# A change to a kernel

A Trainium2 kernel in raw Bass. Each change is traced through the code before it is run; then its result is given, and at the end why.

## The inputs

From the reference program:

~~~python
D_MODEL = 2048
BATCH = 1
SEQ = 1024
DEPTH = 2
DEC_BATCH = 8
DEC_SEQ = 1
PAST_LEN = 8192
PAGE_SIZE = 128
N_A_LAYERS = DEPTH // 2
N_B_LAYERS = DEPTH - N_A_LAYERS
LRU_WIDTH = D_MODEL
LRU_BLOCKS = 8
LRU_BLOCK_W = LRU_WIDTH // LRU_BLOCKS
CONV_W = 4
LRU_C = 8.0
HEAD_DIM = 64
N_Q_HEADS = D_MODEL // HEAD_DIM
N_KV_HEADS = 8
GROUP = N_Q_HEADS // N_KV_HEADS
ATT_WIDTH = N_Q_HEADS * HEAD_DIM
KV_WIDTH = N_KV_HEADS * HEAD_DIM
WINDOW = 128
BLOCK = WINDOW
N_BUCKETS = 32
MAX_DISTANCE = 128
RMS_EPS = 1e-6
NEG_INF = -1e30
kernel_name = "yoco_rglru_swa_sink_decoder_step"
_drawn_inputs = setup_inputs
def setup_inputs(seed: int = 0) -> dict:
    key = jax.random.key(seed)
    ks = jax.random.split(key, 32)
    def nrm(k, shape, scale):
        return jax.random.normal(k, shape, jnp.float32) * scale
    win_rows = min(WINDOW, PAST_LEN)
    u = jax.random.uniform(ks[10], (N_A_LAYERS, LRU_WIDTH), jnp.float32, 0.9, 0.999)
    s = u ** (1.0 / LRU_C)
    a_lambda = jnp.log(s) - jnp.log1p(-s)
    return {
        "x_prompt": nrm(ks[0], (BATCH, SEQ, D_MODEL), 1.0),
        "x_sample": nrm(ks[1], (DEC_BATCH, DEC_SEQ, D_MODEL), 1.0),
        "state_conv": nrm(ks[2], (N_A_LAYERS, DEC_BATCH, CONV_W - 1, LRU_WIDTH), 1.0),
        "state_h": nrm(ks[3], (N_A_LAYERS, DEC_BATCH, LRU_WIDTH), 0.5),
        "cache_k": nrm(ks[4], (DEC_BATCH, win_rows, N_KV_HEADS, HEAD_DIM), 1.0),
        "cache_v": nrm(ks[5], (DEC_BATCH, win_rows, N_KV_HEADS, HEAD_DIM), 1.0),
        "a_norm_pre": 1.0 + nrm(ks[6], (N_A_LAYERS, D_MODEL), 0.05),
        "a_norm_post": 1.0 + nrm(ks[7], (N_A_LAYERS, D_MODEL), 0.05),
        "a_w_in": nrm(ks[8], (N_A_LAYERS, D_MODEL, 2 * LRU_WIDTH), D_MODEL ** -0.5),
        "a_conv_w": nrm(ks[9], (N_A_LAYERS, CONV_W, LRU_WIDTH), CONV_W ** -0.5),
        "a_conv_b": nrm(ks[11], (N_A_LAYERS, LRU_WIDTH), 0.02),
        "a_w_r": nrm(ks[12], (N_A_LAYERS, LRU_BLOCKS, LRU_BLOCK_W, LRU_BLOCK_W), LRU_BLOCK_W ** -0.5),
        "a_b_r": nrm(ks[13], (N_A_LAYERS, LRU_WIDTH), 0.02),
        "a_w_i": nrm(ks[14], (N_A_LAYERS, LRU_BLOCKS, LRU_BLOCK_W, LRU_BLOCK_W), LRU_BLOCK_W ** -0.5),
        "a_b_i": nrm(ks[15], (N_A_LAYERS, LRU_WIDTH), 0.02),
        "a_lambda": a_lambda,
        "a_w_out": nrm(ks[16], (N_A_LAYERS, LRU_WIDTH, D_MODEL), LRU_WIDTH ** -0.5),
        "kv_norm": 1.0 + nrm(ks[17], (D_MODEL,), 0.05),
        "w_kv": nrm(ks[18], (D_MODEL, 2 * KV_WIDTH), D_MODEL ** -0.5),
        "b_norm_pre": 1.0 + nrm(ks[19], (N_B_LAYERS, D_MODEL), 0.05),
        "b_norm_post": 1.0 + nrm(ks[20], (N_B_LAYERS, D_MODEL), 0.05),
        "b_w_qg": nrm(ks[21], (N_B_LAYERS, D_MODEL, 2 * ATT_WIDTH), D_MODEL ** -0.5),
        "b_sinks": nrm(ks[22], (N_B_LAYERS, N_Q_HEADS), 1.0),
        "b_w_out": nrm(ks[23], (N_B_LAYERS, ATT_WIDTH, D_MODEL), ATT_WIDTH ** -0.5),
        "rel_bias_table": nrm(ks[24], (N_BUCKETS, N_Q_HEADS), 0.5),
    }
def setup_inputs(seed=0):
    import zlib
    import numpy as np
    out = dict(_drawn_inputs(seed))
    spreads = {}
    factors = {'a_b_r': 8.0, 'a_b_i': 7.35, 'b_sinks': 7.483}
    for name, (base, spread) in spreads.items():
        noise = np.random.default_rng([zlib.crc32(name.encode()), seed]).standard_normal(out[name].shape)
        drawn = base * np.exp(spread * noise) if base else spread * noise
        out[name] = __import__('jax').numpy.asarray(drawn.astype(out[name].dtype))
    for name, factor in factors.items():
        out[name] = (out[name] * factor).astype(out[name].dtype)
    return out
~~~

## The kernel

This version passes the check below. Parts that the changes do not touch are left out, as marked.

~~~python
from contextlib import ExitStack
import concourse.bass as bass
import concourse.mybir as mybir
import numpy as np
F32 = mybir.dt.float32
F32R = mybir.dt.float32r
ALU = mybir.AluOpType
ACT = mybir.ActivationFunctionType
AXX = mybir.AxisListType.X
P = 128
D = 2048
SEQ = 1024
NB = 8
NT = SEQ + NB
GROUPS = 3
TG = NT // GROUPS
KT = D // P
QK = 4
NQ = KT // QK
BLK = 128
NBLK = SEQ // BLK
HD = 64
NH = D // HD
NKV = 8
KVW = NKV * HD
CONV = 4
NBUCKET = 32
MAXDIST = 128
EPS = 1e-6
NEG = -1e30
BW = 3 * BLK
LRU_C = 8.0
TINY = 2.0 ** -113
R_GPRE, R_GPOST, R_CW, R_CB, R_BR, R_BI, R_LAM, R_GKV, R_BPRE, R_BPOST, R_SC, R_SH = 0, 1, 2, 6, 7, 8, 9, 10, 11, 12, 13, 37
NROW = R_SH + NB
NOC = 20
A_ITERS, B_ITERS = 8, 4
A_SPLITS = 4 * NQ + 2
O_ITERS = KT // 2
# ... lines 40 to 53 left out
def build(nc, t):
    ctx = ExitStack()
    with ctx:
        program(nc, t, ctx)
def program(nc, t, ctx):
    def sb(name, shape, dt=F32, where=ctx):
        return where.enter_context(nc.sbuf_tensor(name, shape, dt))
    def dram(name, shape):
        return nc.dram_tensor(name, shape, F32, kind="Internal").ap()
    def sem(name):
        return ctx.enter_context(nc.semaphore(name))
# ... lines 65 to 74 left out
    xsp = sb("xsp", [P, KT, 2, NT], F32R)
    land = xsp[:, :, :, :].bitcast(F32)
    wsp = sb("wsp", [P, NQ, 2, QK, P], F32R)
    raw = sb("raw", [P, NQ, QK, P])
    rstd = sb("rstd", [P, NT])
# ... lines 80 to 85 left out
    ones = sb("ones", [P, P])
# ... lines 87 to 92 left out
    bsm = sb("bsm", [P, NH])
# ... lines 94 to 98 left out
    dg = sb("dg", [P, 2, P], where=z)
    ohx = sb("ohx", [NBUCKET + 1, BW + P], where=z)
    tab = sb("tab", [NBUCKET + 1, 2, NH], where=z)
# ... lines 102 to 140 left out
    ps = ctx.enter_context(nc.psum_tensor("ps", [P, 8, 512], F32))
    SETS = (0, 3)
    X0, X1 = 6, 7
    S = {n: sem(n) for n in (
# ... lines 145 to 152 left out
    LAND = [S[f"land_in{i}"] for i in range(NQ)]
    RAW = [S[f"raw{i}"] for i in range(NQ)]
    O2_ORDER = (1, 2, 3, 0)
    FIN_LANDED = [96, 96, 96, 80]
    X1_SLOTS = (2, 3, 0, 1)
    G1_SLOTS = (2, 3, 2, 3)
    CREDIT = NQ
    Q_O1 = 16 * A_ITERS
    Q_B = Q_O1 + 64
    Q_O2 = Q_B + 160
    Q_END = Q_O2 + 64
    C_O1, C_B, C_O2 = Q_O1 // NQ, Q_B // NQ, Q_O2 // NQ
    W_O1 = A_SPLITS * A_ITERS
    W_B = W_O1 + 64
    W_O2 = W_B + 160
    def grp(g):
        return slice(g * TG, (g + 1) * TG)
    def hold(eng, s, v):
        eng.wait_ge(s, v)
        eng.sem_inc(S["held"], 1)
    def chunk_done(eng, c):
        eng.wait_ge(S["w_used"], c * NQ + NQ + CREDIT)
    class Chain:
        def __init__(self, eng, s, base=0, per=0, i=0):
            self.eng, self.s, self.base, self.per, self.i, self.n = eng, s, base, per, i, 0
        def step(self, op):
            op.then_inc(self.s, 1)
            self.n += 1
        def wait(self):
            self.eng.wait_ge(self.s, self.i * self.per + (self.base + self.n))
        def link(self, op):
            self.step(op)
            self.wait()
        def end(self, iters=1):
            assert not self.per or self.n == self.per, self.n
            return self.base + (self.per * iters if self.per else self.n)
    w_in = t["a_w_in"][0].rearrange("(k p) n -> p k n", p=P)
    w_r = t["a_w_r"][0].rearrange("n (k p) c -> n p k c", p=P)
    w_i = t["a_w_i"][0].rearrange("n (k p) c -> n p k c", p=P)
# ... lines 192 to 195 left out
    B_CHUNKS = [("k", 0), ("v", 0), ("q", 0), ("q", 1), ("g", 0), ("q", 2), ("g", 1), ("q", 3), ("g", 2), ("g", 3)]
    ATT_AT = [3, 4, 6, 8]
    Q_CHUNK, G_CHUNK = [2, 3, 5, 7], [4, 6, 8, 9]
    NBC = len(B_CHUNKS)
    block = ctx.enter_context(nc.Block())
    @block.sync
    def _(sp):
        sp.dma_start(ident[:], t["ident"]).then_inc(S["const_in"], 16)
        par = [(R_GPRE, t["a_norm_pre"]), (R_GPOST, t["a_norm_post"]), (R_CW, t["a_conv_w"][0]),
               (R_CB, t["a_conv_b"]), (R_BR, t["a_b_r"]), (R_BI, t["a_b_i"]), (R_LAM, t["a_lambda"]),
               (R_GKV, t["kv_norm"].rearrange("(a n) -> a n", a=1)), (R_BPRE, t["b_norm_pre"]),
               (R_BPOST, t["b_norm_post"]), (R_SC, t["state_conv"][0].rearrange("b w n -> (b w) n")),
               (R_SH, t["state_h"][0])]
        for r, src in par:
            sp.dma_start(xr[r:r + src.shape[0], 2, :], src).then_inc(S["par_in"], 16)
        sp.dma_start(ohx[:], t["onehot"]).then_inc(S["tab_in"], 16)
        sp.dma_start(tab[0:NBUCKET, 0, :], t["rel_bias_table"]).then_inc(S["tab_in"], 16)
        sp.dma_start(nsk[:], bass.AP(t["b_sinks"].tensor, 0, [[0, P], [1, NH]])).then_inc(S["tab_in"], 16)
        sp.dma_start(skp[:], t["b_sinks"]).then_inc(S["tab_in"], 16)
        xs = t["x_sample"].rearrange("b o n -> (b o) n")
        for n in range(9):
            slot = n % 3
            if n == 2:
                sp.wait_ge(S["par_turned"], 2)
            elif n > 2:
                sp.wait_ge(S["x_squared"], n - 2)
            if n < 8:
                sp.dma_start(xr[:, slot, :], t["x_prompt"][0, n * P:(n + 1) * P, :]).then_inc(S[f"x_in{slot}"], 16)
            else:
                sp.dma_start(xr[0:NB, slot, :], xs).then_inc(S[f"x_in{slot}"], 16)
        sp.dma_start(t["sample_conv"][0, :, 0:2, :], t["state_conv"][0, :, 1:3, :]).then_inc(S["state_out"], 16)
        def quarter(slot, src, split_before):
            sp.wait_ge(S["w_split"], split_before + 1 + CREDIT)
            sp.dma_start(raw[:, slot, :, :], src).then_inc(RAW[slot], 16)
        def chunk(w, col, base, order=range(NQ)):
            for j, kq in enumerate(order):
                quarter(j, w[:, kq * QK:(kq + 1) * QK, bass.ds(col, P)], base + j - NQ)
        def lands(kq, used, stored, srcs, n=QK):
            sp.wait_ge(S["w_used"], used + kq + 1 + CREDIT)
            for sm, v in stored:
                sp.wait_ge(S[sm], v)
            for half, src, cols in srcs:
                sp.dma_start(land[:, kq * QK:kq * QK + n, half, 0:cols],
                             src[kq * QK:kq * QK + n, :, 0:cols].rearrange("k p n -> p k n")).then_inc(LAND[kq], 16)
        with sp.Fori(0, A_ITERS) as i:
            b = i * A_SPLITS
            for n, off in enumerate((0, P, D)):
                for j in range(NQ):
                    quarter(j, w_in[:, j * QK:(j + 1) * QK, bass.ds(i * 256 + off, P)], b + n * NQ + j - NQ)
            for slot, w in ((0, w_r), (1, w_i)):
                sp.wait_ge(S["w_split"], b + 2 * NQ + slot + 1 + CREDIT)
                sp.dma_start(raw[:, slot, :, :].rearrange("p a b -> p (a b)").rearrange("p (k c) -> p k c", k=2),
                             w[bass.ds(i, 1)].rearrange("o p k c -> p (o k) c")).then_inc(RAW[slot], 16)
            for j, last in enumerate((10, 11, 14, 15)):
                quarter(G1_SLOTS[j], w_in[:, j * QK:(j + 1) * QK, bass.ds(i * 256 + D + P, P)], b + last)
        chunk(w_oa, 0, W_O1)
        for kq in range(NQ):
            n = QK if kq < NQ - 1 else QK - 2
            lands(kq, Q_O1 - NQ, [(f"y_out{m}", 32 * kq + 8 * n + 16) for m in range(2)], [(1, y_t, NT)], n)
        chunk(w_oa, P, W_O1 + NQ)
        with sp.Fori(1, O_ITERS) as i:
            for m in range(2):
                chunk(w_oa, i * 256 + m * P, i * 8 + m * NQ + W_O1)
        chunk(w_kv, 0, W_B)
        for kq in range(NQ):
            lands(kq, Q_B - NQ, [(f"o_out{m}", 32 * (kq + 1) + 16) for m in range(2)] + [("xt_out0", 16 * 5), ("xt_out1", 16 * 4)],
                  [(0, o_t, NT), (1, x_t, NT)])
        def group(i, first):
            b = i * 40 + W_B
            for c, (what, j) in enumerate(B_CHUNKS):
                if what == "q":
                    sp.wait_ge(S["b_used"], i * 4 + j + 1)
                    sp.dma_start(bb[:, j % 2, :, :], bias_blk[bass.ds(i * 8 + j * 2, 2)].rearrange("h q k -> q h k"))\
                        .then_inc(S[f"b_in{j % 2}"], 16)
                if first and c == 0:
                    continue
                w, off = {"k": (w_kv, i * P), "v": (w_kv, i * P + KVW), "q": (w_qg, i * 512 + j * P),
                          "g": (w_qg, i * 512 + j * P + D)}[what]
                chunk(w, off, b + c * NQ)
        sp.wait_ge(S["blk_out"], 16)
        group(0, True)
        with sp.Fori(1, B_ITERS) as i:
            group(i, False)
        chunk(w_ob, 0, W_O2, O2_ORDER)
        for n in range(4):
            sp.wait_ge(S[f"x1_out{n}"], 80)
        sp.wait_ge(S["kv_out"], 64 * B_ITERS + 64)
        sp.wait_ge(S["w_used"], Q_O2 - NQ + 1 + CREDIT)
        for cache, new, dst in ((t["cache_k"], t["sample_k"], kc), (t["cache_v"], t["sample_v"], vc)):
            cr = cache.rearrange("b r h d -> b r (h d)").rearrange("b r (c n) -> b c r n", c=4)
            nr = new.rearrange("b o h d -> b (o h d)").rearrange("b (c n) -> b c n", c=4)
            for b in range(NB):
                there = S["smp_k_in" if dst is kc else "smp_v_in"]
                sp.dma_start(dst[1:P, :, b, :], cr[b, :, 1:P, :].rearrange("c r n -> r c n")).then_inc(there, 16)
                sp.dma_start(dst[0:1, :, b, :], nr[b:b + 1]).then_inc(there, 16)
# ... lines 291 to 313 left out
    def _(pool):
        pool.sem_inc(S["w_split"], CREDIT)
        pool.memset(ones[:], 1.0).then_inc(S["ones_ready"], 1)
        def split(slot, loads, free, count, gain, k0, also=None, gained=None):
            hold(pool, RAW[slot], loads * 16)
# ... lines 319 to 322 left out
            if gain is None:
                pool.tensor_copy(hi, w).then_inc(S["w_hi"], 1)
                hold(pool, S["w_hi"], count)
                pool.tensor_tensor(lo, w, hi.bitcast(F32), ALU.subtract).then_inc(S["w_split"], 1)
                return
            for k in range(QK):
# ... lines 329 to 334 left out
            hold(pool, S["w_hi"], count)
            pool.tensor_tensor(lo, w, hi.bitcast(F32), ALU.subtract).then_inc(S["w_split"], 1)
        pool.wait_ge(S["par_turned"], 2)
        with pool.Fori(0, A_ITERS) as i:
            n = i * A_SPLITS
# ... lines 340 to 347 left out
        def out_phase(loads, qb, wb):
            with pool.Fori(0, O_ITERS) as i:
                for m in range(2):
                    for j in range(NQ):
                        split(j, i * 2 + m + 1 + loads[j], i * 8 + m * NQ + j - NQ + qb, i * 8 + m * NQ + j + 1 + wb, None, 0)
        pool.wait_ge(S["ri_done"], 12 * A_ITERS + 1)
        loads = [4 * A_ITERS, 4 * A_ITERS, 5 * A_ITERS, 5 * A_ITERS]
        out_phase(loads, Q_O1, W_O1)
        loads = [n + KT for n in loads]
        def scale_tiles(rstd_count, landed, step):
            pool.wait_ge(S["rstd_ready"], rstd_count)
            for kq in range(NQ):
                pool.wait_ge(LAND[kq], landed[kq])
                with pool.Fori(0, QK // step) as n:
                    a = land[:, bass.ds(n * step + (kq * QK + step - 1), 1), 0, :].rearrange("p o n -> p (o n)")
                    pool.tensor_tensor(a, a, rstd[:], ALU.mult).then_inc(S["x1_scaled"], 1)
        def group(i, chunks):
            for c in chunks:
                for j in range(NQ):
                    split(j, i * NBC + c + 1 + loads[j], i * 40 + c * NQ + j - NQ + Q_B, i * 40 + c * NQ + j + 1 + W_B,
                          R_GKV if c < 2 else R_BPRE, j * QK, gained=i * 40 + c * NQ + j + 1)
        group(0, [0])
        scale_tiles(2, [48] * NQ, 1)
        group(0, range(1, NBC))
        with pool.Fori(1, B_ITERS) as i:
            group(i, range(NBC))
        loads = [n + NBC * B_ITERS for n in loads]
        out_phase(loads, Q_O2, W_O2)
        scale_tiles(4, FIN_LANDED, 2)
    @block.tensor
    def _(pe):
        pe.sem_inc(S["w_used"], CREDIT)
        pe.sem_inc(S["ri_done"], 1)
        pe.wait_ge(S["const_in"], 16)
        pe.wait_ge(S["par_in"], 16 * 12)
        for k in range(KT):
            op = pe.transpose(ps[:, X0 + k // 8, (k % 8) * NROW:(k % 8 + 1) * NROW], xr[0:NROW, 2, k * P:(k + 1) * P],
                              ident[0:NROW, 0:NROW])
        op.then_inc(S["x_turned"], 1)
        for n in range(9):
            w = P if n < 8 else NB
            pe.wait_ge(S[f"x_in{n % 3}"], 16 * (n // 3 + 1))
            for j in range(NQ):
                if n >= 2:
                    pe.wait_ge(S["x_staged"], (n - 2) * NQ + j + 1)
                elif n == 1:
                    pe.wait_ge(S["par_turned"], 2)
                for k in range(QK):
                    op = pe.transpose(ps[:, 4 * (n % 2) + j, k * P:k * P + w],
                                      xr[0:w, n % 3, (j * QK + k) * P:(j * QK + k + 1) * P], ident[0:w, 0:w])
                op.then_inc(S["x_turned"], 1)
        def gemm(c, w0, which, ready, parts=None, slots=range(NQ), order=range(NQ),
                 before=None):
            b0 = SETS[which]
            pe.wait_ge(S["psum_read"], c + 1)
            for j in range(NQ):
                if before is not None:
                    before(j)
                if ready is not None:
                    pe.wait_ge(S["stage_used"], ready + (j + 1) * QK)
                pe.wait_ge(S["w_split"], w0 + j + 1 + CREDIT)
                for k in range(QK):
                    kk = order[j] * QK + k
                    for n, (wh, xh) in enumerate(((0, 0), (0, 1), (1, 0))):
                        for g in range(GROUPS):
                            op = pe.matmul(ps[:, b0 + g, 0:TG], wsp[:, slots[j], wh, k, :], xsp[:, kk, xh, grp(g)],
                                           start=(j == 0 and k == 0 and n == 0),
                                           stop=(j == NQ - 1 and k == QK - 1 and n == 2))
                    if k == QK - 1:
                        op.then_inc(S["w_used"], 1)
                    if k % 2 == 1 and parts:
                        for f in parts.get(j * 2 + k // 2, ()):
                            f()
        def tables_and_rms():
            pe.wait_ge(S["tab_ready"], 1)
            pe.wait_ge(S["tab_in"], 64)
            pe.wait_ge(S["x_staged"], 9 * NQ)
            pe.matmul(ps[0:NH, 3, 0:BW], tab[:, 0, :], ohx[:, 0:BW], start=True, stop=True)
            pe.matmul(ps[:, 4, 0:NH], ohx[:, BW:BW + P], tab[:, 1, :], start=True, stop=True).then_inc(S["bias_mm"], 1)
            pe.wait_ge(S["ones_ready"], 1)
            for n in range(9):
                w = P if n < 8 else NB
                pe.wait_ge(S["diag"], n + 1)
                pe.matmul(ps[:, (6, 7, 5)[n // 4], (n % 4) * P:(n % 4) * P + w], ones[0:w, :], dg[0:w, n % 2, 0:w],
                          start=True, stop=True).then_inc(S["diag_mm"], 1)
        def gates(i, g, m):
            if g == 0 and m == 0:
                pe.wait_ge(S["w_split"], i * A_SPLITS + 14 + CREDIT)
            if m == 0:
                pe.wait_ge(S["conv_lo"], i * 3 + g + 1)
            for gate in range(2):
                pe.wait_ge(S["r_read" if gate == 0 else "i_read"], i * 6 + g * 2 + m + 1)
                for k in range(2):
                    for n, (wh, xh) in enumerate(((0, 0), (0, 1), (1, 0))):
                        col = k * 256 + m * P
                        w = wsp[:, gate, wh].rearrange("p a b -> p (a b)")[:, col:col + P]
                        op = pe.matmul(ps[:, X0 + gate, 0:TG], w, csp[:, g % 2, xh, k, :],
                                       start=(k == 0 and n == 0), stop=(k == 1 and n == 2))
                op.then_inc(S["ri_done"], 1)
        def a_block(i, c0_parts=None):
            w0, c0 = i * A_SPLITS, i * 4
            gemm(c0, w0, 0, None, c0_parts)
            if c0_parts is not None:
                pe.wait_ge(S["rstd_ready"], 1)
            gemm(c0 + 1, w0 + 4, 1, None)
            gemm(c0 + 2, w0 + 8, 0, None)
            gemm(c0 + 3, w0 + 14, 1, None, {n: [lambda n=n: gates(i, n // 2, n % 2)] for n in range(6)}, G1_SLOTS)
        pe.wait_ge(S["x_lo"], 9)
        a_block(0, {1: [tables_and_rms]})
        with pe.Fori(1, A_ITERS) as i:
            a_block(i)
        def out_phase(c_base, w_base, ready, order):
            for m in range(2):
                gemm(m + c_base, m * NQ + w_base, m, ready, order=range(NQ) if m else order)
            with pe.Fori(1, O_ITERS) as i:
                for m in range(2):
                    gemm(i * 2 + m + c_base, i * 8 + m * NQ + w_base, m, None)
        def norm_sum(count, reads):
            pe.wait_ge(S["psum_read"], reads)
            pe.wait_ge(S["acc_ready"], count)
            for g in range(GROUPS):
                op = pe.matmul(ps[:, 5 + g, 0:TG], ones[:], acc[:, grp(g)], start=True, stop=True)
            op.then_inc(S["norm_mm"], 1)
        out_phase(C_O1, W_O1, 0, range(NQ))
        pe.wait_ge(S["psum_read"], C_B + 2)
        pe.wait_ge(S["oc_ready"], 1)
        for k in range(KT):
# ... lines 475 to 477 left out
        pe.wait_ge(S["oc_sb"], 1)
        pe.wait_ge(S["rstd_ready"], 2)
        def scores(i, j, b, bank):
            n = i * 32 + j * NBLK + b
            pe.wait_ge(S["s_read"], n + 1)
            if b == 0:
                pe.wait_ge(S["psum_read"], i * NBC + Q_CHUNK[j] + C_B + 3)
            e, lo = j // 2, max(b - 1, 0) * BLK
            for hf in range(2):
                keys, r = (k1 if hf == e else k2), slice(hf * HD, hf * HD + HD)
                op = pe.matmul(ps[:, bank + hf, (BLK if b == 0 else 0):2 * BLK], q[r, j % 2, b * BLK:(b + 1) * BLK],
                               keys[r, lo:(b + 1) * BLK], start=True, stop=True)
            op.then_inc(S["s_done"], 1)
        def turn(i, j, b):
            n = i * 32 + j * NBLK + b
            pe.wait_ge(S["p_ready"], n + 1)
            pe.wait_ge(S["pt_lo"], n + 1)
            if b == 0 and j == 0:
                pe.wait_ge(S["kv_ready"], i + 1)
                pe.wait_ge(S["v_lo"], i + 1)
            for hf in range(2):
                for kt in range(1 if b == 0 else 0, 2):
                    op = pe.transpose(ps[:, X0, (hf * 2 + kt) * P:(hf * 2 + kt + 1) * P],
                                      pp[:, b % 2, hf, kt * P:(kt + 1) * P], ident[:])
            op.then_inc(S["p_turned"], 1)
        def mix(i, j, b):
            n = i * 32 + j * NBLK + b
            pe.wait_ge(S["pt_lo"], n + 2)
            pe.wait_ge(S["o_read"], n + 1)
            first = 1 if b == 0 else 0
            for kt in range(first, 2):
                v = vn[:, b - 1 + kt, j // 2].rearrange("p v d -> p (v d)")
                for part, p in enumerate((pt[:, b % 2], ptl[:, :, :])):
                    op = pe.matmul(ps[:, X1, 0:2 * BLK], v, p[:, :, kt * P:(kt + 1) * P],
                                   start=(kt == first and part == 0), stop=(kt == 1 and part == 1))
            op.then_inc(S["o_done"], 1)
        def turn_kv(i):
            pe.wait_ge(S["psum_read"], i * NBC + C_B + 4)
            pe.wait_ge(S["pt_lo"], i * 32 + 1)
            pe.wait_ge(S["o_read"], i * 32 + 1)
            for b in range(NBLK):
                op = pe.transpose(ps[:, X0 + b // 4, (b % 4) * P:(b % 4 + 1) * P], gb[:, b * BLK:(b + 1) * BLK], ident[:])
            pe.transpose(ps[0:NB, 3, 0:P], gb[:, SEQ:NT], ident[:])
            pe.transpose(ps[:, 3, P:2 * P], k1[:, SEQ - BLK:SEQ], ident[:])
            op = pe.transpose(ps[0:NB, 3, 2 * P:3 * P], k1[:, SEQ:NT], ident[:])
            op.then_inc(S["v_turned"], 1)
        def squares(kq):
            for k in range(kq * QK, kq * QK + QK):
                pe.wait_ge(S["x1_sq"], k + 1)
                for g in range(GROUPS):
                    op = pe.matmul(ps[:, 5 + g, 0:TG], ones[:], stg[:, X1_SLOTS[k % 4], 1, grp(g)], start=(k == 0), stop=(k == KT - 1))
                op.then_inc(S["x1_sum"], 1)
        def body(i, first):
            parts = [{} for _ in range(NBC)]
            def at(slot, f):
                parts[slot // 8].setdefault(slot % 8, []).append(f)
# ... lines 534 to 544 left out
            for c in range(NBC):
                if c == 1 and first:
                    pe.wait_ge(S["rstd_ready"], 3)
                if c - 1 in ATT_AT:
                    j = ATT_AT.index(c - 1)
# ... lines 550 to 594 left out
        norm_sum(2, C_O2 + KT + 2)
        pe.wait_ge(S["rstd_ready"], 4)
        for k in range(KT):
            b0, y = SETS[k % 2], land[:, k, 0, :]
# ... lines 599 to 604 left out
    def _(act):
# ... lines 606 to 611 left out
        act.sem_inc(S["pt_lo"], 1)
        act.sem_inc(S["r_read"], 1)
        act.sem_inc(S["fin_sb"], 2)
        act.sem_inc(S["x1_sum"], 4)
        act.wait_ge(S["x_turned"], 1)
        for n in range(2):
            act.activation(prm[:, n * 8:n * 8 + 8, :].rearrange("p a b -> p (a b)"), ps[:, X0 + n, 0:8 * NROW], ACT.Copy)\
                .then_inc(S["par_turned"], 1)
        act.wait_ge(S["root_in"], 1)
        act.activation(spt[:, 1, :], spt[:, 0, :], ACT.Exp, scale=-1.0).then_inc(S["root_done"], 1)
        for n in range(9):
            w = P if n < 8 else NB
            if n >= 2:
                act.wait_ge(S["x_lo"], n - 1)
                act.wait_ge(S[f"xt_out{n % 2}"], 16 * (n // 2))
            for j in range(NQ):
                act.wait_ge(S["x_turned"], n * NQ + j + 2)
                act.activation(st[:, n % 2, j * QK:(j + 1) * QK, 0:w],
                               ps[:, 4 * (n % 2) + j, 0:QK * P].rearrange("p (k c) -> p k c", k=QK)[:, :, 0:w], ACT.Copy)\
                    .then_inc(S["x_staged"], 1)
            xt = xr[0:w, n % 3, :]
            act.activation(xt, xt, ACT.Square, accum_out=sxs[0:w, 0, n:n + 1]).then_inc(S["x_squared"], 1)
            act.wait_ge(S["x_staged"], (n + 1) * NQ)
            act.dma_start(x_t[:, :, n * P:n * P + w].rearrange("k p c -> p k c"), st[:, n % 2, :, 0:w])\
                .then_inc(S[f"xt_out{n % 2}"], 16)
        act.wait_ge(S["bias_sb"], 1)
        act.dma_start(bias_row[:, :], rstd[0:NH, 0:BW]).then_inc(S["bias_out"], 16)
        act.wait_ge(S["bias_out"], 16)
        act.dma_start(bias_blk[:, :, :], bass.AP(bias_row.tensor, BLK - 1, [[BW, NH], [-1, BLK], [1, 2 * BLK]]))\
            .then_inc(S["blk_out"], 16)
        act.wait_ge(S["root_in"], 2)
        act.activation(sxs[:, 1, 0:8], sxs[:, 0, 0:8], ACT.Sqrt).then_inc(S["root_done"], 1)
        act.activation(sxs[0:NB, 1, 8:9], sxs[0:NB, 0, 8:9], ACT.Sqrt).then_inc(S["root_done"], 1)
        def conv_hi(i, g):
            act.activation(csp[:, g % 2, 0, :, :], cv[:, :, grp(g)], ACT.Copy).then_inc(S["conv_hi"], 1)
        def gate_tanh(src, n, which):
            for g in range(GROUPS):
                act.wait_ge(S["gs_ready"], n * GROUPS + g + 1)
                act.activation(ps[:, SETS[which] + g, 0:TG], src[:, grp(g)], ACT.Tanh, scale=0.5)\
                    .then_inc(S["gt_ready"], 1)
        def restage(loaded, cols, quarters, tiles=QK):
            for kq in quarters:
                act.wait_ge(LAND[kq], loaded)
                for k in range(kq * QK, kq * QK + tiles):
                    act.activation(xsp[:, k, 0, 0:cols], land[:, k, 1, 0:cols], ACT.Copy).then_inc(S["stage_hi"], 1)
        A_STEPS = 12
        def recurrent(i, last):
# ... lines 659 to 662 left out
            gate_tanh(gs, i * 2, 0)
            for g in range(GROUPS):
                for m in range(2):
                    u0 = i * 12 + g * 4 + m * 2
                    k = i * 2 + m
                    hold(act, S["ri_done"], u0 + 2)
                    hm = h[:, m, grp(g)]
                    act.activation(hm, ps[:, X0, 0:TG], ACT.Tanh, bias=hbr[:, bass.ds(k, 1)], scale=0.5).then_inc(S["r_read"], 1)
                    hold(act, S["ri_done"], u0 + 3)
                    act.activation(ps[:, X1, 0:TG], ps[:, X1, 0:TG], ACT.Tanh, bias=hbi[:, bass.ds(k, 1)], scale=0.5)\
# ... lines 673 to 688 left out
            if last:
                restage(16, NT, (2,))
                restage(16, NT, (3,), 2)
                act.wait_ge(S["w_used"], Q_O1 + CREDIT)
                for m in range(2):
                    act.wait_ge(S["y_ready"], i * 2 + m + 1)
                    act.activation(xsp[:, KT - 2 + m, 0, :], (gs[:], g1)[m], ACT.Copy).then_inc(S["stage_hi"], 1)
                return
            for m in range(2):
# ... lines 698 to 702 left out
        def out_phase(c_base, before):
            with act.Fori(0, O_ITERS) as i:
                for m in range(2):
                    c = i * 2 + m
                    chunk_done(act, c + c_base)
                    act.wait_ge(S[f"o_out{m}"], i * 16 + 16 * O_ITERS * before + 16)
                    act.wait_ge(S["o_sq"], c + KT * before + 1)
                    for g in range(GROUPS):
                        act.activation(stg[:, m, 0, grp(g)], ps[:, SETS[m] + g, 0:TG], ACT.Copy)
                        op = act.activation(stg[:, m, 1, grp(g)], ps[:, SETS[m] + g, 0:TG], ACT.Square)
                    op.then_inc(S["psum_read"], 1)
                    act.wait_ge(S["psum_read"], c + c_base + 3)
                    act.dma_start(o_t[bass.ds(c, 1)].rearrange("o p n -> (o p) n"), stg[:, m, 0, :]).then_inc(S[f"o_out{m}"], 16)
        def root_of_norm(n):
            act.activation(warm[:, n - 1:n], ident[:, 0:1], ACT.Sqrt)
            for g in range(GROUPS):
                act.wait_ge(S["root_in"], 2 + (n - 1) * GROUPS + g + 1)
                act.activation(rstd[:, grp(g)], rstd[:, grp(g)], ACT.Sqrt).then_inc(S["root_done"], 1)
        out_phase(C_O1, 0)
        act.wait_ge(S["oc_turned"], 1)
# ... lines 723 to 731 left out
        with act.Fori(0, 4) as i:
            for s in range(4):
                k = i * 4 + s
                x1, sq = stg[:, X1_SLOTS[s], 0, :], stg[:, X1_SLOTS[s], 1, :]
                hold(act, S["x1_ready"], k + 1)
                act.activation(xsp[:, bass.ds(k, 1), 0, :].rearrange("p o n -> p (o n)"), x1, ACT.Copy).then_inc(S["stage_hi"], 1)
                act.wait_ge(S["x1_sum"], k + 1)
                act.activation(sq, x1, ACT.Square).then_inc(S["x1_sq"], 1)
# ... lines 740 to 745 left out
        def keys_values(i):
# ... lines 747 to 751 left out
            for n in range(2):
                act.activation(vn[:, n * 4:n * 4 + 4, :, 0, :], ps[:, X0 + n, :].rearrange("p (b e d) -> p b e d", e=2, d=HD), ACT.Copy)
            act.activation(kvo[:, 0, :], ps[:, X1, 3 * P:4 * P], ACT.Copy).then_inc(S["v_hi"], 1)
            act.activation(ol[HD:HD + NB, 0:P], ps[0:NB, 3, 0:P], ACT.Copy)
            act.activation(kvo[:, 1, :], ps[:, 3, P:2 * P], ACT.Copy)
            act.activation(ol[HD:HD + NB, P:2 * P], ps[0:NB, 3, 2 * P:3 * P], ACT.Copy).then_inc(S["kv_ready"], 1)
            act.wait_ge(S["kv_ready"], i + 1)
            col = bass.ds(i * P, P)
# ... lines 760 to 763 left out
        def exps(i, j, b):
            n = i * 32 + j * NBLK + b
            lo = BLK if b == 0 else 0
            act.wait_ge(S["negm"], n + 1)
            act.activation(mx[:, 3, :], mx[:, 2, :], ACT.Exp)
            for hf in range(2):
                s = pp[:, b % 2, hf, lo:2 * BLK]
                op = act.activation(s, s, ACT.Exp, bias=mx[:, 1, hf:hf + 1], accum_out=mx[:, 4, hf:hf + 1])
            op.then_inc(S["p_exp"], 1)
        def turned(i, j, b):
            n = i * 32 + j * NBLK + b
            act.wait_ge(S["p_turned"], n + 1)
            if b == 0:
                act.activation(pt[:, 0, :, BLK:2 * BLK], ps[:, X0, :].rearrange("p (h c) -> p h c", h=2)[:, :, BLK:2 * BLK], ACT.Copy)\
                    .then_inc(S["pt_ready"], 1)
            else:
                act.activation(pt[:, b % 2, :, :].rearrange("p h c -> p (h c)"), ps[:, X0, :], ACT.Copy).then_inc(S["pt_ready"], 1)
        def output_low(i, j, b):
            act.wait_ge(S["o_done"], i * 32 + j * NBLK + b + 1)
            act.activation(ol[0:HD, :], ps[HD:P, X1, 0:2 * BLK], ACT.Copy).then_inc(S["o_low"], 1)
        def store_y(i, j):
            act.wait_ge(S["y_ready"], i * 4 + j + 1 + 2 * A_ITERS)
            act.dma_start(y_t[bass.ds(i * 4 + j, 1), :, 0:SEQ].rearrange("o p n -> (o p) n"), q[:, j % 2, 0:SEQ])\
                .then_inc(S[f"yb_out{j % 2}"], 16)
# ... lines 788 to 817 left out
        with act.Fori(0, 4) as i:
            for s in range(4):
# ... lines 820 to 823 left out
                for n in range(2):
                    act.activation(yn[:, n * 512:(n + 1) * 512], ps[:, b0 + n, :], ACT.Copy)
                act.activation(rows[0:NB, bass.ds(k * P, P)], ps[0:NB, b0 + 2, 0:P], ACT.Copy).then_inc(S["fin_sb"], 1)
                act.wait_ge(S["fin_sb"], k + 3)
                act.dma_start(yp[bass.ds(k, 1)].rearrange("o p b c -> p (o b) c"), yn.rearrange("p (b c) -> p b c", c=P))\
# ... lines 829 to 831 left out
    def _(dve):
        own = Chain(dve, S["dve_step"])
        for n, v in (("psum_read", 2), ("o_sq", 2), ("s_read", 1),
                     ("o_read", 1), ("i_read", 1)):
            dve.sem_inc(S[n], v)
        dve.wait_ge(S["tab_in"], 64)
        own.link(dve.memset(tab[NBUCKET:NBUCKET + 1, :, :], 1.0))
        own.link(dve.tensor_scalar(sxs[0:1, 0, 0:16], skp[0:1, 0:16], 1.0, None, ALU.mult))
# ... lines 840 to 845 left out
        for half in range(2):
            src = sxs[0:1, half, :].rearrange("p (c e j w) -> p c e j w", c=2, e=2, j=2)
            dst = skp[0:1, half * 16:half * 16 + 16].rearrange("p (c e j w) -> p c e j w", c=2, e=2, j=2)
            for e in range(2):
                for w in range(2):
                    for c in range(2):
                        own.step(dve.tensor_copy(dst[:, c, e, :, w], src[:, c, e, :, w ^ e]))
        own.wait()
        dve.tensor_scalar(nsk[:], nsk[:], -1.0, None, ALU.mult).then_inc(S["tab_ready"], 1)
        dve.wait_ge(S["par_turned"], 2)
        lam = prm[:, :, R_LAM]
        own.link(dve.tensor_scalar(spt[:, 2, :], lam, -1.0, None, ALU.mult))
        dve.tensor_tensor(spt[:, 0, :], lam, spt[:, 2, :], ALU.max).then_inc(S["root_in"], 1)
        own.step(dve.tensor_scalar(hbr[:], prm[:, :, R_BR], 0.5, None, ALU.mult))
        own.step(dve.tensor_scalar(hbi[:], prm[:, :, R_BI], 0.5, None, ALU.mult))
        own.link(dve.tensor_scalar(spt[:, 2, :], spt[:, 2, :], 0.0, 2.0, ALU.max, ALU.mult))
        dve.wait_ge(S["root_done"], 1)
# ... lines 863 to 869 left out
            own.link(dve.tensor_tensor(sp2[:], sp2[:], s2_, ALU.mult))
            own.link(dve.tensor_scalar(sp2[:], sp2[:], 1.0 / n, None, ALU.add))
        own.link(dve.scalar_tensor_tensor(out=sp2[:], in0=sp2[:], scalar=4.0, in1=s_, op0=ALU.mult, op1=ALU.mult))
        own.link(dve.tensor_tensor(sp2[:], sp2[:], spt[:, 2, :], ALU.add))
        own.step(dve.tensor_scalar(nsp4[:], sp2[:], -2.0, None, ALU.mult))
        for n in range(9):
            w = P if n < 8 else NB
            cols = slice(n * P, n * P + w)
            dve.wait_ge(S["x_staged"], (n + 1) * NQ)
            dve.tensor_tensor(xsp[:, :, 0, cols], st[:, n % 2, :, 0:w], prm[:, :, R_GPRE:R_GPRE + 1].to_broadcast([P, KT, w]), ALU.mult)\
                .then_inc(S["x_hi"], 1)
            dve.wait_ge(S["x_hi"], n + 1)
            for k in range(KT):
                op = dve.scalar_tensor_tensor(out=xsp[:, k, 1, cols], in0=st[:, n % 2, k, 0:w], scalar=prm[:, k, R_GPRE:R_GPRE + 1],
                                              in1=xsp[:, k, 0, cols].bitcast(F32), op0=ALU.mult, op1=ALU.subtract)
            op.then_inc(S["x_lo"], 1)
        dve.wait_ge(S["x_squared"], 9)
        dve.wait_ge(S["bias_mm"], 1)
        own.step(dve.tensor_copy(bsm[:], ps[:, 4, 0:NH]))
        dve.tensor_copy(rstd[0:NH, 0:BW], ps[0:NH, 3, 0:BW]).then_inc(S["bias_sb"], 1)
        def mean_eps(out, in_):
            return dve.tensor_scalar(out, in_, 1.0 / D, EPS, ALU.mult, ALU.add)
        own.step(mean_eps(sxs[:, 0, 0:8], sxs[:, 0, 0:8]))
        mean_eps(sxs[0:NB, 0, 8:9], sxs[0:NB, 0, 8:9]).then_inc(S["root_in"], 1)
        dve.wait_ge(S["root_done"], 3)
        own.step(dve.reciprocal(sxs[:, 1, 0:8], sxs[:, 1, 0:8]))
        own.link(dve.reciprocal(sxs[0:NB, 1, 8:9], sxs[0:NB, 1, 8:9]))
        for n in range(9):
            w = P if n < 8 else NB
            if n >= 2:
                dve.wait_ge(S["diag_mm"], n - 1)
            dve.tensor_scalar(dg[0:w, n % 2, 0:w], ident[0:w, 0:w], sxs[0:w, 1, n:n + 1], None, ALU.mult).then_inc(S["diag"], 1)
        dve.wait_ge(S["diag_mm"], 9)
        dve.wait_ge(S["bias_out"], 16)
        own.step(dve.tensor_copy(rstd[:, 0:512], ps[:, 6, :]))
        own.step(dve.tensor_copy(rstd[:, 512:SEQ], ps[:, 7, :]))
        dve.tensor_copy(rstd[:, SEQ:NT], ps[:, 5, 0:NB]).then_inc(S["rstd_ready"], 1)
        dve.wait_ge(S["rstd_ready"], 1)
        dve.wait_ge(S["xt_out0"], 16 * 5)
        dve.wait_ge(S["xt_out1"], 16 * 4)
        own.link(dve.memset(u[:, 0:4], 0.0))
        def evac(c, dst, which, scale=None, last=None):
            chunk_done(dve, c)
            for g in range(GROUPS):
                src = ps[:, SETS[which] + g, 0:TG]
                if scale is None:
                    op = dve.tensor_tensor(dst[:, grp(g)], src, rstd[:, grp(g)], ALU.mult)
                else:
                    op = dve.scalar_tensor_tensor(out=dst[:, grp(g)], in0=src, scalar=scale, in1=rstd[:, grp(g)],
                                                  op0=ALU.mult, op1=ALU.mult)
                if last is None:
                    op.then_inc(S["gs_ready"], 1)
            if last is not None:
                op.then_inc(last, 1)
        def silu(n, dst, which):
            for g in range(GROUPS):
                dve.wait_ge(S["gt_ready"], n * GROUPS + g + 1)
                op = dve.scalar_tensor_tensor(out=dst[:, grp(g)], in0=ps[:, SETS[which] + g, 0:TG], scalar=1.0,
                                              in1=dst[:, grp(g)], op0=ALU.add, op1=ALU.mult)
            op.then_inc(S["psum_read"], 1)
        A_STEPS = 22
        base = own.end()
        def restage(before, cols, quarters, tiles=QK):
            for n, kq in enumerate(quarters):
                for k in range(kq * QK, kq * QK + tiles):
                    dve.wait_ge(S["stage_hi"], before + n * QK + k % QK + 1)
                    dve.tensor_tensor(xsp[:, k, 1, 0:cols], land[:, k, 1, 0:cols], xsp[:, k, 0, 0:cols].bitcast(F32), ALU.subtract)\
                        .then_inc(S["stage_used"], 1)
        def recurrent(i, last):
# ... lines 939 to 941 left out
                def col(r, w=1, k=k):
                    return prm[:, bass.ds(k, 1), r:r + w].rearrange("p o n -> p (o n)")
# ... lines 944 to 961 left out
            def conv_lo(g):
                dve.wait_ge(S["conv_hi"], i * 3 + g + 1)
                dve.tensor_tensor(csp[:, g % 2, 1, :, :], cv[:, :, grp(g)], csp[:, g % 2, 0, :, :].bitcast(F32), ALU.subtract)\
                    .then_inc(S["conv_lo"], 1)
# ... lines 966 to 1014 left out
        def out_phase(c_base, before):
            with dve.Fori(0, O_ITERS) as i:
                for m in range(2):
                    c = i * 2 + m
                    dve.wait_ge(S["psum_read"], c + c_base + 3)
                    dve.wait_ge(S["o_sq"], c + KT * before + 2)
                    dve.tensor_tensor(acc[:], acc[:], stg[:, m, 1, :], ALU.add).then_inc(S["o_sq"], 1)
            dve.wait_ge(S["o_sq"], KT * (before + 1) + 2)
        def clear_acc():
            own.link(dve.memset(acc[:], 0.0))
        def norm(n, summed):
            dve.wait_ge(*summed)
            for g in range(GROUPS):
                mean_eps(rstd[:, grp(g)], ps[:, 5 + g, 0:TG]).then_inc(S["root_in"], 1)
            for g in range(GROUPS):
                dve.wait_ge(S["root_done"], 3 + (n - 1) * GROUPS + g + 1)
                op = dve.reciprocal(rstd[:, grp(g)], rstd[:, grp(g)])
            op.then_inc(S["rstd_ready"], 1)
            dve.wait_ge(S["rstd_ready"], n + 1)
        own = Chain(dve, S["dve_step"], base)
        dve.wait_ge(S["y_out0"], 16 * A_ITERS)
        dve.wait_ge(S["y_out1"], 16 * A_ITERS)
        dve.wait_ge(S["stage_used"], KT)
        clear_acc()
# ... lines 1039 to 1083 left out
        def softmax_out(i, j, b):
            n = i * 32 + j * NBLK + b
            lo = BLK if b == 0 else 0
            dve.wait_ge(S["p_exp"], n + 1)
            own.link(dve.tensor_tensor(mx[:, 5, :], mx[:, 3, :], mx[:, 4, :], ALU.add))
            own.link(dve.reciprocal(mx[:, 5, :], mx[:, 5, :]))
            for hf in range(2):
                s = pp[:, b % 2, hf, lo:2 * BLK]
                op = dve.tensor_scalar(s, s, mx[:, 5, hf:hf + 1], None, ALU.mult)
            op.then_inc(S["p_ready"], 1)
        def output(i, j, b):
            n = i * 32 + j * NBLK + b
            dve.wait_ge(S["o_low"], n + 1)
            for hf in range(2):
                op = dve.tensor_tensor(q[hf * HD:hf * HD + HD, j % 2, b * BLK:(b + 1) * BLK],
                                       ps[0:HD, X1, hf * BLK:(hf + 1) * BLK], ol[0:HD, hf * BLK:(hf + 1) * BLK], ALU.add)
            op.then_inc(S["o_read"], 1)
        def probs_lo(i, j, b):
            dve.wait_ge(S["pt_ready"], i * 32 + j * NBLK + b + 2)
            lo = BLK if b == 0 else 0
            dve.tensor_tensor(ptl[:, :, lo:2 * BLK], ps[:, X0, :].rearrange("p (h c) -> p h c", h=2)[:, :, lo:2 * BLK],
                              pt[:, b % 2, :, lo:2 * BLK].bitcast(F32), ALU.subtract).then_inc(S["pt_lo"], 1)
        def values_lo(i):
            dve.wait_ge(S["v_hi"], i + 1)
            for n in range(2):
                v = vn[:, n * 4:n * 4 + 4]
                op = dve.tensor_tensor(v[:, :, :, 1, :], ps[:, X0 + n, :].rearrange("p (b e d) -> p b e d", e=2, d=HD),
                                       v[:, :, :, 0, :].bitcast(F32), ALU.subtract)
            op.then_inc(S["v_lo"], 1)
        def chunk_out(i, c):
# ... lines 1114 to 1127 left out
            else:
                evac(cc, gb, c % 2)
        def gate_out(i, c, step):
            j = B_CHUNKS[c][1]
            if step == 0:
                silu(i * 4 + j + 2 * A_ITERS, gb, c % 2)
            else:
                dve.wait_ge(S["psum_read"], i * NBC + c + C_B + 3)
                own.step(dve.tensor_copy(gsm[:, bass.ds(i * 4 + j, 1), :].rearrange("p o n -> p (o n)"), gb[:, SEQ:NT]))
                dve.wait_ge(S["o_read"], i * 32 + j * NBLK + NBLK + 1)
                dve.scalar_tensor_tensor(out=q[:, j % 2, 0:SEQ], in0=q[:, j % 2, 0:SEQ], scalar=0.5, in1=gb[:, 0:SEQ],
                                         op0=ALU.mult, op1=ALU.mult).then_inc(S["y_ready"], 1)
                dve.wait_ge(S["y_ready"], i * 4 + j + 1 + 2 * A_ITERS)
        base = own.end()
        with dve.Fori(0, B_ITERS) as i:
# ... lines 1143 to 1157 left out
        own = Chain(dve, S["dve_step"], own.end(B_ITERS))
# ... lines 1159 to 1203 left out
        own.link(dve.scalar_tensor_tensor(out=qs[:, :, 0, :], in0=qs[:, :, 0, :], scalar=0.5, in1=gsm[:], op0=ALU.mult, op1=ALU.mult))
        chunk_done(dve, C_O2 - 1)
        dve.tensor_copy(xsp[:, :, 0, SEQ:NT], qs[:, :, 0, :]).then_inc(S["smp_split"], 1)
        dve.wait_ge(S["smp_split"], 1)
        dve.tensor_tensor(xsp[:, :, 1, SEQ:NT], qs[:, :, 0, :], xsp[:, :, 0, SEQ:NT].bitcast(F32), ALU.subtract)\
# ... lines 1209 to 1234 left out
_OUTS = [("y_prompt", (1, SEQ, D)), ("y_sample", (NB, 1, D)), ("prompt_conv", (1, 1, 3, D)), ("prompt_h", (1, 1, D)),
         ("prompt_k", (1, BLK, NKV, HD)), ("prompt_v", (1, BLK, NKV, HD)), ("sample_conv", (1, NB, 3, D)),
         ("sample_h", (1, NB, D)), ("sample_k", (NB, 1, NKV, HD)), ("sample_v", (NB, 1, NKV, HD))]
def kernel(**inputs):
# ... lines 1239 to 1242 left out
    for name, a in {**inputs, "ident": np.eye(P, dtype=np.float32), "onehot": bucket_one_hot()}.items():
        a = np.ascontiguousarray(a)
        arrays[f"in_{name}"] = a
        t[name] = nc.dram_tensor(f"in_{name}", a.shape, mybir.dt.from_np(a.dtype), kind="ExternalInput").ap()
    for name, shape in _OUTS:
        t[name] = nc.dram_tensor(f"out_{name}", shape, F32, kind="ExternalOutput").ap()
# ... lines 1249 to 1252 left out
~~~

## The check

Each version is built for the chip and then run in the instruction-level simulator with its race detector on. The run must end, and the outputs must be finite and agree with the reference within bounds. A version can fail by a data race, a semaphore race, a deadlock, NaN or inf, wrong values, a read of memory that it has not written, or a refusal by the build. The simulator fills memory that was never written with NaN and refuses most reads of bytes that still belong to an earlier tile.

## Change 1, to the kernel above

~~~diff
--- before.py
+++ after.py
@@ -219,6 +219,9 @@
                 sp.wait_ge(S["par_turned"], 2)
             elif n > 2:
                 sp.wait_ge(S["x_squared"], n - 2)
+            if n == 3:
+                for j in range(NQ):
+                    sp.dma_start(raw[:, j, :, :], w_in[:, j * QK:(j + 1) * QK, 0:P]).then_inc(RAW[j], 16)
             if n < 8:
                 sp.dma_start(xr[:, slot, :], t["x_prompt"][0, n * P:(n + 1) * P, :]).then_inc(S[f"x_in{slot}"], 16)
             else:
@@ -237,9 +240,11 @@
             for half, src, cols in srcs:
                 sp.dma_start(land[:, kq * QK:kq * QK + n, half, 0:cols],
                              src[kq * QK:kq * QK + n, :, 0:cols].rearrange("k p n -> p k n")).then_inc(LAND[kq], 16)
-        with sp.Fori(0, A_ITERS) as i:
+        def a_loads(i, first):
             b = i * A_SPLITS
             for n, off in enumerate((0, P, D)):
+                if first and n == 0:
+                    continue
                 for j in range(NQ):
                     quarter(j, w_in[:, j * QK:(j + 1) * QK, bass.ds(i * 256 + off, P)], b + n * NQ + j - NQ)
             for slot, w in ((0, w_r), (1, w_i)):
@@ -248,6 +253,9 @@
                              w[bass.ds(i, 1)].rearrange("o p k c -> p (o k) c")).then_inc(RAW[slot], 16)
             for j, last in enumerate((10, 11, 14, 15)):
                 quarter(G1_SLOTS[j], w_in[:, j * QK:(j + 1) * QK, bass.ds(i * 256 + D + P, P)], b + last)
+        a_loads(0, True)
+        with sp.Fori(1, A_ITERS) as i:
+            a_loads(i, False)
         chunk(w_oa, 0, W_O1)
         for kq in range(NQ):
             n = QK if kq < NQ - 1 else QK - 2
@@ -384,18 +392,39 @@
             op = pe.transpose(ps[:, X0 + k // 8, (k % 8) * NROW:(k % 8 + 1) * NROW], xr[0:NROW, 2, k * P:(k + 1) * P],
                               ident[0:NROW, 0:NROW])
         op.then_inc(S["x_turned"], 1)
-        for n in range(9):
+        pe.wait_ge(S["par_turned"], 2)
+        def turn_x(n):
             w = P if n < 8 else NB
             pe.wait_ge(S[f"x_in{n % 3}"], 16 * (n // 3 + 1))
             for j in range(NQ):
-                if n >= 2:
-                    pe.wait_ge(S["x_staged"], (n - 2) * NQ + j + 1)
-                elif n == 1:
-                    pe.wait_ge(S["par_turned"], 2)
+                if n >= 1:
+                    pe.wait_ge(S["x_staged"], (n - 1) * NQ + j + 1)
                 for k in range(QK):
-                    op = pe.transpose(ps[:, 4 * (n % 2) + j, k * P:k * P + w],
+                    op = pe.transpose(ps[:, 4 + j, k * P:k * P + w],
                                       xr[0:w, n % 3, (j * QK + k) * P:(j * QK + k + 1) * P], ident[0:w, 0:w])
                 op.then_inc(S["x_turned"], 1)
+        def first_chunk(g, quarters):
+            for j in quarters:
+                pe.wait_ge(S["x_lo"], 3 * g + 3)
+                pe.wait_ge(S["w_split"], j + 1 + CREDIT)
+                for k in range(QK):
+                    for n, (wh, xh) in enumerate(((0, 0), (0, 1), (1, 0))):
+                        op = pe.matmul(ps[:, g, 0:TG], wsp[:, j, wh, k, :], xsp[:, j * QK + k, xh, grp(g)],
+                                       start=(j == 0 and k == 0 and n == 0), stop=(j == NQ - 1 and k == QK - 1 and n == 2))
+                if g == GROUPS - 1:
+                    op.then_inc(S["w_used"], 1)
+        def bias_table():
+            pe.wait_ge(S["tab_ready"], 1)
+            pe.wait_ge(S["tab_in"], 64)
+            pe.matmul(ps[0:NH, 3, 0:BW], tab[:, 0, :], ohx[:, 0:BW], start=True, stop=True)
+            pe.matmul(ps[:, 2, 0:NH], ohx[:, BW:BW + P], tab[:, 1, :], start=True, stop=True).then_inc(S["bias_mm"], 1)
+        def token_rms():
+            pe.wait_ge(S["ones_ready"], 1)
+            for n in range(9):
+                w = P if n < 8 else NB
+                pe.wait_ge(S["diag"], n + 1)
+                out = ps[:, X0 + n // 4, (n % 4) * P:(n % 4) * P + w] if n < 8 else ps[:, 0, 3 * P:3 * P + NB]
+                pe.matmul(out, ones[0:w, :], dg[0:w, n % 2, 0:w], start=True, stop=True).then_inc(S["diag_mm"], 1)
         def gemm(c, w0, which, ready, parts=None, slots=range(NQ), order=range(NQ),
                  before=None):
             b0 = SETS[which]
@@ -418,18 +447,6 @@
                     if k % 2 == 1 and parts:
                         for f in parts.get(j * 2 + k // 2, ()):
                             f()
-        def tables_and_rms():
-            pe.wait_ge(S["tab_ready"], 1)
-            pe.wait_ge(S["tab_in"], 64)
-            pe.wait_ge(S["x_staged"], 9 * NQ)
-            pe.matmul(ps[0:NH, 3, 0:BW], tab[:, 0, :], ohx[:, 0:BW], start=True, stop=True)
-            pe.matmul(ps[:, 4, 0:NH], ohx[:, BW:BW + P], tab[:, 1, :], start=True, stop=True).then_inc(S["bias_mm"], 1)
-            pe.wait_ge(S["ones_ready"], 1)
-            for n in range(9):
-                w = P if n < 8 else NB
-                pe.wait_ge(S["diag"], n + 1)
-                pe.matmul(ps[:, (6, 7, 5)[n // 4], (n % 4) * P:(n % 4) * P + w], ones[0:w, :], dg[0:w, n % 2, 0:w],
-                          start=True, stop=True).then_inc(S["diag_mm"], 1)
         def gates(i, g, m):
             if g == 0 and m == 0:
                 pe.wait_ge(S["w_split"], i * A_SPLITS + 14 + CREDIT)
@@ -444,16 +461,28 @@
                         op = pe.matmul(ps[:, X0 + gate, 0:TG], w, csp[:, g % 2, xh, k, :],
                                        start=(k == 0 and n == 0), stop=(k == 1 and n == 2))
                 op.then_inc(S["ri_done"], 1)
-        def a_block(i, c0_parts=None):
+        def a_block(i, c1_parts=None):
             w0, c0 = i * A_SPLITS, i * 4
-            gemm(c0, w0, 0, None, c0_parts)
-            if c0_parts is not None:
-                pe.wait_ge(S["rstd_ready"], 1)
-            gemm(c0 + 1, w0 + 4, 1, None)
+            if c1_parts is None:
+                gemm(c0, w0, 0, None)
+            gemm(c0 + 1, w0 + 4, 1, None, c1_parts)
             gemm(c0 + 2, w0 + 8, 0, None)
             gemm(c0 + 3, w0 + 14, 1, None, {n: [lambda n=n: gates(i, n // 2, n % 2)] for n in range(6)}, G1_SLOTS)
-        pe.wait_ge(S["x_lo"], 9)
-        a_block(0, {1: [tables_and_rms]})
+        for n in range(3):
+            turn_x(n)
+        bias_table()
+        turn_x(3)
+        turn_x(4)
+        first_chunk(0, (0, 1))
+        turn_x(5)
+        first_chunk(0, (2, 3))
+        turn_x(6)
+        turn_x(7)
+        first_chunk(1, range(NQ))
+        turn_x(8)
+        first_chunk(2, range(NQ))
+        pe.wait_ge(S["bias_sb"], 1)
+        a_block(0, {1: [token_rms]})
         with pe.Fori(1, A_ITERS) as i:
             a_block(i)
         def out_phase(c_base, w_base, ready, order):
@@ -627,7 +656,7 @@
             for j in range(NQ):
                 act.wait_ge(S["x_turned"], n * NQ + j + 2)
                 act.activation(st[:, n % 2, j * QK:(j + 1) * QK, 0:w],
-                               ps[:, 4 * (n % 2) + j, 0:QK * P].rearrange("p (k c) -> p k c", k=QK)[:, :, 0:w], ACT.Copy)\
+                               ps[:, 4 + j, 0:QK * P].rearrange("p (k c) -> p k c", k=QK)[:, :, 0:w], ACT.Copy)\
                     .then_inc(S["x_staged"], 1)
             xt = xr[0:w, n % 3, :]
             act.activation(xt, xt, ACT.Square, accum_out=sxs[0:w, 0, n:n + 1]).then_inc(S["x_squared"], 1)
@@ -885,7 +914,7 @@
             op.then_inc(S["x_lo"], 1)
         dve.wait_ge(S["x_squared"], 9)
         dve.wait_ge(S["bias_mm"], 1)
-        own.step(dve.tensor_copy(bsm[:], ps[:, 4, 0:NH]))
+        own.step(dve.tensor_copy(bsm[:], ps[:, 2, 0:NH]))
         dve.tensor_copy(rstd[0:NH, 0:BW], ps[0:NH, 3, 0:BW]).then_inc(S["bias_sb"], 1)
         def mean_eps(out, in_):
             return dve.tensor_scalar(out, in_, 1.0 / D, EPS, ALU.mult, ALU.add)
@@ -903,7 +932,7 @@
         dve.wait_ge(S["bias_out"], 16)
         own.step(dve.tensor_copy(rstd[:, 0:512], ps[:, 6, :]))
         own.step(dve.tensor_copy(rstd[:, 512:SEQ], ps[:, 7, :]))
-        dve.tensor_copy(rstd[:, SEQ:NT], ps[:, 5, 0:NB]).then_inc(S["rstd_ready"], 1)
+        dve.tensor_copy(rstd[:, SEQ:NT], ps[:, 0, 3 * P:3 * P + NB]).then_inc(S["rstd_ready"], 1)
         dve.wait_ge(S["rstd_ready"], 1)
         dve.wait_ge(S["xt_out0"], 16 * 5)
         dve.wait_ge(S["xt_out1"], 16 * 4)
~~~

### Trace

**Step 1. The hunks, in order.**
- sync, x loop: at `n == 3`, four loads of `w_in` columns 0:P into `raw[:, j]`, each incrementing `RAW[j]` by 16.
- sync, `a_loads`: block 0 is peeled and its `n == 0` quarters are skipped; the loop runs from 1.
- tensor, `turn_x`: transposes always use banks 4..7, with the wait `x_staged >= (n-1)*NQ+j+1`. `par_turned` is waited on first.
- tensor, `first_chunk`: chunk 0 is done one column group at a time into banks 0, 1, 2. `w_used` is incremented only at g = 2.
- tensor, `bias_table`: bank 3, and bank 2 columns 0:32 (formerly bank 4). `token_rms`: banks 6, 7, and bank 0 columns 384:392 (formerly bank 5).
- tensor, removal of `tables_and_rms`: its `x_staged >= 36` wait goes with it.
- tensor, `a_block` and its caller: chunk 0 is skipped for block 0, `token_rms` moves into chunk 1, the `rstd_ready` wait goes and a `bias_sb` wait comes in.
- scalar: staging reads `ps[:, 4 + j]`. vector: `bsm` is read from bank 2, the last `rstd` columns from bank 0.

**Step 2. The early raw loads.** Could these overwrite a buffer in use, or miscount `RAW`? The old first trip waited for `w_split >= 0 + j - NQ + 1 + CREDIT` = j + 1, at most 4, which Pool's initial `sem_inc(S["w_split"], CREDIT)` already meets. So no ordering on data is lost. The next load of slot j is n = 1 with `split_before` = 4 + j - 4 = j, so it waits for `w_split >= j + 5`, that is, after split j of the first chunk. Per slot, `RAW[j]` receives the same number of increments in the same order. Block 0 otherwise issues the same list. Most of `split`'s body is left out, but its printed first line `hold(pool, RAW[slot], loads * 16)` still sees one load.

**Step 3. Transposes into banks 4..7.** Parameter rows sit in banks 6 and 7 first; `pe.wait_ge(S["par_turned"], 2)` precedes `turn_x(0)`, and both ACT copies out of those banks have then finished.
- n = 0: no staging wait, banks free.
- n = 1, j = 0: `x_staged >= 1`, the ACT copy of tile 0 from bank 4. j = 3: `x_staged >= 4`, from bank 7.
- n = 8, j = 3: `x_staged >= 32`, tile 7 from bank 7.

ACT's side waits for `x_turned >= n*NQ + j + 2`; the parameter turn gives 1 and each quarter one more, so n = 0, j = 0 needs 2. Single buffering of each bank is thus closed in both directions.

**Step 4. Can the new PE order deadlock?** `first_chunk(0, (0, 1))` follows `turn_x(4)` and needs `x_lo >= 3` and `w_split >= 6`. Tiles 0..2 are already turned, so ACT stages them and DVE reaches x_lo = 3. The raw loads go out at sync n = 3, after `x_squared >= 1`, which depends on tile 0 only. `bias_table` needs `tab_ready`, which DVE produces before its tile loop and without needing PE. `first_chunk(1)` needs x_lo 6; tiles 0..7 have been turned. `first_chunk(2)` needs 9, after `turn_x(8)`. DVE's tile loop waits only for `x_staged` and its own `x_hi`. No cycle appears in the printed lines.

**Step 5. Are the column groups covered?** TG = 1032 / 3 = 344. Group 0 is columns 0..343, tiles 0..2. Group 1 is 344..687, within tiles 2..5. Group 2 is 688..1031, tiles 5..8. The waits 3, 6 and 9 suffice. Start is on j = 0, k = 0, n = 0 for each group, each in its own bank, so no group's start clears another's bits. `w_used` gains 4 in total, as `gemm` would give.

**Step 6. Bank 2: who reads the bias column, and when?** PE writes it in `bias_table`:
`pe.matmul(ps[:, 2, 0:NH], ohx[:, BW:BW + P], tab[:, 1, :], ...).then_inc(S["bias_mm"], 1)`.
DVE reads it with `own.step(dve.tensor_copy(bsm[:], ps[:, 2, 0:NH]))`, which stands after the entire nine-tile loop and after `dve.wait_ge(S["x_squared"], 9)`.

PE writes bank 2 again in `first_chunk(2, range(NQ))`: `ps[:, g, 0:TG]` with g = 2 is columns 0..343, which contains 0:32. What holds that write behind the DVE copy?
- `pe.wait_ge(S["x_lo"], 9)`: DVE increments `x_lo` on the last tile's subtraction, which comes before the `bsm` copy in DVE's stream. It does not cover the copy.
- `pe.wait_ge(S["w_split"], j + 1 + CREDIT)`: at most 8, already waited for in `first_chunk(0, (2, 3))`, before `turn_x(8)`. x_lo 9, and so the copy, can only come after `turn_x(8)`. Hidden lines of `split` cannot change this.
- `pe.wait_ge(S["bias_sb"], 1)`: it would cover the copy, since `bias_sb` is incremented by the DVE instruction after it, but it stands after `first_chunk(2, range(NQ))`.

In the other direction, does DVE wait for anything that follows the `first_chunk(2)` matmuls? Between its tile loop and the copy it waits only for `x_squared` and `bias_mm`, both earlier, and the loop's own waits are for `x_staged` and `x_hi`, earlier too. So the two accesses are unordered both ways.

**Step 7. How close are they in time?** The `x_lo` increment to 9 releases PE's first group-2 matmul. DVE's next waits, `x_squared >= 9` and `bias_mm >= 1`, can already be met: ACT's square of tile 8 needs only its turn, and the bias matmul came much earlier. Both engines then go for bank 2 together. PE's first matmul has start set and overwrites columns 0:32, so `bsm` may also receive projection partial sums. The Trainium skill's PSUM page says that a TensorE write and a VectorE read of one bank and quadrant at the same time raise a collision rather than being arbitrated. The same bytes are involved here too.

**Step 8. Remaining places.** Bank 3: the bias table is read by DVE before `bias_sb`, and chunk 1 (banks 3..5) starts after that wait. Banks 4..7 after tile 8: x_lo 9 implies `x_staged >= 36`, so the removed wait is replaced. `token_rms` n = 8 writes bank 0 columns 384..391, outside chunk 0's 0..343; its start clears bits only, and chunk 0 has finished accumulating. DVE reads it after `diag_mm >= 9`, and the next bank 0 matmul is chunk 2, which waits for `psum_read >= 3`. The first two credits come from DVE's initial increment; the third comes after DVE's use of chunk 0, behind `rstd_ready`. Whether hidden `recurrent` lines alter that order is not visible.

**Step 9. Weighing.** The fault met first is in bank 2: group 2 of the first chunk is released by `x_lo` 9 while DVE has yet to copy `bsm` from the same columns. It is unordered on every schedule. Wrong bias values could follow, but the unordered access itself comes first. The forecast is that the race detector reports a PE write against the DVE read in PSUM bank 2.

Verdict before the run: it fails with a data race (chance of passing: 4 in 100).

### Result

The version failed with a data race.

~~~text
PsumBankConflict: PSUM bank conflict (core 0): PE WRITE(ps) and the earlier DVE READ(ps) both use PSUM bank 2, partitions 0-31, and nothing orders them: the earlier instruction is DVE instruction #217 and engine PE is only synchronized with DVE instructions through #216.
Prior Instruction I-12391 : DVE TensorCopy wait:S[bias_mm]>=1 out=[dt.float32@bsm_set:[[32, 128], [1, 32]]] in=[dt.float32@ps_set+1024:[[4096, 128], [1, 32]]]  update:S[dve_step]++1
Current Instruction I-3665 :  PE Matmult wait:S[w_split]>=5 out=[dt.float32@ps_set+1024:[[4096, 128], [1, 344]]] in=[dt.float32r@xsp_set+688:[[33024, 128], [1, 344]], dt.float32r@wsp_set:[[4096, 128], [1, 128]]] start_tensor_calc=True stop_tensor_calc=False tile_size=(128, 128) tile_position=(0, 0) 
~~~

## Trying a fix

Step 6 found this fault: DVE instruction #217 is the `bsm` copy, PE's I-3665 the 344-column start matmul of `first_chunk(2, range(NQ))` in bank 2, partitions 0-31. The repair must put the existing `bias_sb` wait ahead of that call.

~~~diff
--- before.py
+++ after.py
@@ -481,6 +481,6 @@
         first_chunk(1, range(NQ))
         turn_x(8)
+        pe.wait_ge(S["bias_sb"], 1)
         first_chunk(2, range(NQ))
-        pe.wait_ge(S["bias_sb"], 1)
         a_block(0, {1: [token_rms]})
         with pe.Fori(1, A_ITERS) as i:
~~~

The DVE instruction after the `bsm` copy raises `bias_sb`, so the wait covers both bias reads before bank 2 is overwritten, and still precedes chunk 1 in bank 3. A deadlock is the new risk, but DVE needs only `x_squared` 9 and `bias_mm`, both reachable after `turn_x(8)`. Bank 0 holds the last `token_rms` column; its read precedes chunk 2 through `psum_read`. Left-out lines leave some doubt about a second fault. Chance of passing: 88 in 100.

The patched version passed the check.

The passing run confirms the order and shows no deadlock; nothing was run on a chip. The patch cures the fault; it also holds the group-2 matmuls behind the DVE copy out of bank 3, which they need not follow. Copying `bsm` inside DVE's loop, after the `bias_mm` wait and before its last `x_lo` increment, could also mend it (not run), so "must" is too strong. "DVE needs only" omits `dve.wait_ge(S["x_staged"], (n + 1) * NQ)`, which `x_lo` 9 already needed and which can also be met after `turn_x(8)`. The last `token_rms` result in bank 0 is eight columns, 384 to 391, not one. The `psum_read` claim rests partly on left-out `recurrent` lines.

## Why change 1 failed

The deciding rule is the check's: accesses by two engines to one PSUM bank in the same 32-partition quadrant need an ordering. In the original kernel the 32 bias columns lay in bank 4, and chunk 1 waited for `rstd_ready`, which follows the copy.

A chip is exposed too: the Trainium skill's PSUM page says simultaneous access by TensorE and VectorE to one bank and quadrant is not arbitrated (not run).

The trace in hindsight. The forecast was right, and steps 6 and 7 decided it. Step 7 is too narrow where it says that the square of tile 8 "needs only its turn": in ACT's stream it also follows the waits for `x_lo` 7 and `xt_out0` 64 and the staging copies. All of these are met before `x_lo` reaches 9, so the conclusion holds.

Step 2 leaned on the mostly omitted `split`, and step 8 left bank 0 partly to hidden `recurrent` lines. The patched version keeps the bank 0 use of `token_rms`, the early loads and the bank 4 to 7 transposes, which settles those doubts for the check.

To carry over. When a change makes a result and a later matmul share a PSUM bank and quadrant, find each instruction on another engine that reads the result and check that a wait before the matmul covers the read itself, not merely the instruction before it on the same engine.
